# A change to a kernel

A Trainium2 kernel in raw Bass. Each change is traced through the code before it is run; then its result is given, and at the end why.

## The inputs

From the reference program:

~~~python
D_MODEL = 1024
BATCH = 1
SEQ = 512
DEPTH = 2
DEC_BATCH = 8
DEC_SEQ = 1
PAST_LEN = 4096
PAGE_SIZE = 128
CHUNK = 128
A_GROUPS = 4
D_A = D_MODEL // 2
A_GROUP_DIM = D_A // A_GROUPS
D_B = D_MODEL // 2
CONV_B_WIDTH = 3
D_C = D_MODEL // 2
CONV_C_WIDTH = 31
N_BRANCHES = 3
D_BR = D_MODEL // 2
D_IN = 2 * D_A + 3 * D_B + 2 * D_C + N_BRANCHES * D_MODEL
N_KEYS = 128
N_EXPERTS = N_KEYS * N_KEYS
PEER_HEADS = 8
PEER_TOPK = 16
D_KEY = 256
D_KEY_HALF = D_KEY // 2
PEER_BLOCK = 128
EPS = 1e-6
kernel_name = "gated_branch_chunkmlp_shortconv_conformer_peer_decode"
_drawn_inputs = setup_inputs
def setup_inputs(seed: int = 0) -> dict:
    key = jax.random.key(seed)
    ks = jax.random.split(key, 30)
    f32 = jnp.float32
    nrm = lambda k, shape, s: jax.random.normal(k, shape, f32) * s
    return {
        "x_prompt": nrm(ks[0], (BATCH, SEQ, D_MODEL), 1.0),
        "x_sample": nrm(ks[1], (DEC_BATCH, DEC_SEQ, D_MODEL), 1.0),
        "c_prompt": nrm(ks[2], (BATCH, D_MODEL), 1.0),
        "c_sample": nrm(ks[3], (DEC_BATCH, D_MODEL), 1.0),
        "state_conv_b": nrm(ks[4], (DEPTH, DEC_BATCH, CONV_B_WIDTH - 1, D_B), 0.5),
        "state_conv_c": nrm(ks[5], (DEPTH, DEC_BATCH, CONV_C_WIDTH - 1, D_C), 0.5),
        "norm_g": 1.0 + nrm(ks[6], (DEPTH, 2, D_MODEL), 0.1),
        "final_g": 1.0 + nrm(ks[7], (D_MODEL,), 0.1),
        "ada_w": nrm(ks[8], (DEPTH, D_MODEL, 6 * D_MODEL), 0.5 * D_MODEL ** -0.5),
        "ada_b": nrm(ks[9], (DEPTH, 6 * D_MODEL), 0.05),
        "w_in": nrm(ks[10], (DEPTH, D_MODEL, D_IN), D_MODEL ** -0.5),
        "ln_a_g": 1.0 + nrm(ks[11], (DEPTH, D_A), 0.1),
        "ln_a_b": nrm(ks[12], (DEPTH, D_A), 0.1),
        "w_spatial": nrm(ks[13], (DEPTH, A_GROUPS, CHUNK, CHUNK), CHUNK ** -0.5),
        "b_spatial": 1.0 + nrm(ks[14], (DEPTH, A_GROUPS, CHUNK), 0.1),
        "conv_b_w": nrm(ks[15], (DEPTH, CONV_B_WIDTH, D_B), CONV_B_WIDTH ** -0.5),
        "conv_c_w": nrm(ks[16], (DEPTH, CONV_C_WIDTH, D_C), CONV_C_WIDTH ** -0.5),
        "conv_c_b": nrm(ks[17], (DEPTH, D_C), 0.1),
        "ln_c_g": 1.0 + nrm(ks[18], (DEPTH, D_C), 0.1),
        "ln_c_b": nrm(ks[19], (DEPTH, D_C), 0.1),
        "w_branch": nrm(ks[20], (DEPTH, N_BRANCHES, D_BR, D_MODEL), D_BR ** -0.5),
        "w_out": nrm(ks[21], (DEPTH, D_MODEL, D_MODEL), D_MODEL ** -0.5),
        "peer_w_query": nrm(ks[22], (DEPTH, D_MODEL, PEER_HEADS * D_KEY), D_MODEL ** -0.5),
        "peer_sub_keys": nrm(ks[23], (DEPTH, PEER_HEADS, 2, N_KEYS, D_KEY_HALF), D_KEY_HALF ** -0.5),
        "peer_u": nrm(ks[24], (DEPTH, N_EXPERTS, D_MODEL), D_MODEL ** -0.5),
        "peer_v": nrm(ks[25], (DEPTH, N_EXPERTS, D_MODEL), PEER_HEADS ** -0.5),
    }
def setup_inputs(seed=0):
    import zlib
    import numpy as np
    out = dict(_drawn_inputs(seed))
    spreads = {}
    factors = {'b_spatial': 2.833, 'ln_c_g': 2.865, 'ln_c_b': 3.403}
    for name, (base, spread) in spreads.items():
        noise = np.random.default_rng([zlib.crc32(name.encode()), seed]).standard_normal(out[name].shape)
        drawn = base * np.exp(spread * noise) if base else spread * noise
        out[name] = __import__('jax').numpy.asarray(drawn.astype(out[name].dtype))
    for name, factor in factors.items():
        out[name] = (out[name] * factor).astype(out[name].dtype)
    return out
~~~

## The kernel

This version passes the check below. Parts that the changes do not touch are left out, as marked.

~~~python
from contextlib import ExitStack
import concourse.bass as bass
from concourse import mybir
F32 = mybir.dt.float32
F32R = mybir.dt.float32r
U32 = mybir.dt.uint32
ALU = mybir.AluOpType
ACT = mybir.ActivationFunctionType
AX_X = mybir.AxisListType.X
P = 128
D = 1024
KC = D // P
SEQ = 512
NS = 8
T = SEQ + NS
HT = T // 2
H1P = SEQ - HT
NC = 1 + NS
DEPTH = 2
BC = 4
WB, WC = 3, 31
EPS = 1e-6
NMOD = 6 * KC
# ... lines 24 to 28 left out
RT_TOK, RT_N = 98, 4
ROUTED = RT_N + 1
# ... lines 31 to 36 left out
ROWS = 5
NEG = -3.0e38
T_V, T_U, T_B, T_C, T_BB, T_BR, T_O, T_Q, T_EU, T_ED = 0, 4, 8, 16, 24, 28, 64, 72, 88, 216
NT = T_ED + NBLK
RAW_PER_SLOT = NT // 4
MIX, FIRST_UP = 5, HP // 4
MIXED = MIX * FIRST_UP
def mixed_tile(p):
    i, s = divmod(p, MIX)
# ... lines 46 to 51 stand in the diff
TILE_STEP = {4 * FIRST_BATCHES + n: (0, w) for n, w in enumerate(OWN_STEPS)}
for _l in range(1, DEPTH):
    TILE_STEP |= {4 * BATCHES * _l + n: (_l - 1, w) for n, w in enumerate(NEXT_STEPS)}
    TILE_STEP |= {4 * BATCHES * _l + len(NEXT_STEPS) + n: (_l, w) for n, w in enumerate((GAP_1,) * 4 + OWN_STEPS[4:])}
assert len(OWN_STEPS) + len(NEXT_STEPS) == NMOD and sorted(TILE_STEP) == list(range(4 * FIRST_BATCHES, NMOD * DEPTH))
# ... lines 57 to 95 left out
        self.eng, self.sem, self.n = eng, sem, 0
    def do(self, ins):
        ins.then_inc(self.sem, 1)
        self.n += 1
    def settle(self):
        self.eng.wait_ge(self.sem, self.n)
    def link(self, ins):
        self.do(ins)
        self.settle()
# ... lines 105 to 110 left out
def build(nc, stream, x_t, c_t, final_g, ada_params, params, hist_b, hist_c, sub_keys,
# ... lines 112 to 115 left out
    rows_v = stream.rearrange("l n p k m -> (l n p) (k m)")
    hid_elems = hid_tok.rearrange("p j t -> (p j t)").unsqueeze(1)
    stream = stream.rearrange("l n p k m -> (l n) p k m")
    with ExitStack() as ctx:
        def sb(stack, name, shape, dt=F32):
            return stack.enter_context(nc.sbuf_tensor(name, shape, dt))
        def sem(name):
            return ctx.enter_context(nc.semaphore(name))
        raw = sb(ctx, "raw", [P, 4, KC, P])
        w_hi = sb(ctx, "w_hi", [P, 4, KC, P], F32R)
        w_lo = sb(ctx, "w_lo", [P, 4, KC, P], F32R)
        a_hi = sb(ctx, "a_hi", [P, KC * T], F32R)
        a_lo = sb(ctx, "a_lo", [P, KC * T], F32R)
# ... lines 129 to 135 stand in the diff
        fin_g = sb(ctx, "fin_g", [P, KC])
        ident = sb(ctx, "ident", [P, P])
        ones = sb(ctx, "ones", [P, P])
        iota_f = sb(ctx, "iota_f", [P, P])
        eps_t = sb(ctx, "eps_t", [P, 1])
        root_of_one = sb(ctx, "root_of_one", [P, 1])
        own_row = sb(ctx, "own_row", [P, 1])
        base_v = sb(ctx, "base_v", [P, 1])
        tmp8 = sb(ctx, "tmp8", [P, NS])
        first = ExitStack()
        cond = sb(first, "cond", [P, KC, NC])
# ... lines 147 to 174 left out
        cin = sb(early, "cin", [P, BC, WB - 1 + SEQ])
        cin_s = sb(early, "cin_s", [P, BC, NS, WB])
        prod_s = sb(early, "prod_s", [P, BC, NS, WB])
        fac = sb(early, "fac", [P, 2, T])
# ... lines 179 to 184 stand in the diff
        y_hi = sb(late, "y_hi", [P, BC, T], F32R)
        y_lo = sb(late, "y_lo", [P, BC, T], F32R)
        late.close()
        trunk.close()
        peer = ExitStack()
        rows = sb(peer, "rows", [P, ROWS, D])
        acc_tok = sb(peer, "acc_tok", [P, D])
# ... lines 192 to 242 left out
        third.close()
        peer.close()
        pg = ctx.enter_context(nc.psum_tensor("pg", [P, 2, 2, 512], F32))
# ... lines 246 to 252 stand in the diff
        keys_in = sem("keys_in")
        consts = sem("consts")
        passed = sem("passed")
        silu_ready = sem("silu_ready")
        ada_used, ada_row_ready, ada_prod, mod_taken = (sem(n) for n in ("ada_used", "ada_row_ready", "ada_prod", "mod_taken"))
        sq_ready, sq_used = sem("sq_ready"), sem("sq_used")
        std_ready, nb_ready, hi_of_nb, a_part = (sem(n) for n in ("std_ready", "nb_ready", "hi_of_nb", "a_part"))
# ... lines 260 to 291 left out
        counts_from_one = [mod_taken, lo_ready, *pg_free, s_prod, s_copied, *hid_out, *g_out, g_free, rt_ready, rt_prod]
        counts_from_two = [g_prod]
        own_act, own_dve, own_pool = sem("own_act"), sem("own_dve"), sem("own_pool")
        def p_(name, rows=slice(0, P)):
            a, b = PAR[name]
            return par[rows, a:b]
        def act_chunk(t, k, h):
            return t[:, k * T + h * HT:k * T + (h + 1) * HT]
        def ring(hi, slot):
            return (w_hi if hi else w_lo)[:, slot]
        def gated_parts(g):
            if g % 2:
                return tuple(t[:, 0:4 * ND].rearrange("p (j t) -> p j t", j=4) for t in (a_hi, a_lo))
# ... lines 305 to 307 left out
        def bank(d):
            return pg[:, d // 2, d % 2] if d < 4 else pm[:, d - 4]
        gate_parts = pm[:, :, :].rearrange("p b (t z j) -> p j z (b t)", t=2, z=2)
# ... lines 311 to 315 left out
        first_tiles = [raw[:, :, :, :], *(t[:, 0:4 * KC * P].rearrange("p (s k m) -> p s k m", s=4, k=KC) for t in (
            merged[:, :, :].rearrange("p k t -> p (k t)"), ys[:, :, :, :].rearrange("p b c t -> p (b c t)"))), last_first[:, :, :, :]]
        gap_tiles = [t[:, 0:KC * P].rearrange("p (k m) -> p k m", k=KC) for z in range(2) for t in (
# ... lines 319 to 325 stand in the diff
        @block.sync
        def _(sp):
            for count in counts_from_one:
                sp.sem_inc(count, 1)
            for count in counts_from_two:
# ... lines 331 to 342 stand in the diff
            for l in range(DEPTH):
                if l == 0:
                    sp.dma_start(fin_g[:, :], final_g).then_inc(fin_in, 16)
                    sp.wait_ge(ada_used, 4)
                for s in range(4):
                    if l:
                        sp.wait_ge(lo_ready, l * NT + (s - 3) + 1)
                    load(l, NMOD + s, s)
                with sp.Fori(1, T_Q // 4) as i:
                    for s in range(4):
                        sp.wait_ge(lo_ready, l * NT + i * 4 + (s - 3) + 1)
                        load(l, i * 4 + (NMOD + s), s)
                for n in range(T_Q, T_EU + 8):
                    sp.wait_ge(lo_ready, l * NT + (n - 3) + 1)
                    load(l, NMOD + (mixed_tile(n - T_Q) if n < T_Q + MIXED else n), n % 4)
                with sp.Fori(0, NBLK // 4) as i:
                    for s in range(4):
                        sp.wait_ge(lo_ready, l * NT + i * 4 + (T_EU + 8 + s - 3) + 1)
                        load(l, i * 4 + (NMOD + T_EU + 8 + s), s)
                        sp.wait_ge(hid_ready, l * NBLK + i * 4 + (s + 1))
                        sp.dma_start(hidden_dram[:, bass.ds(i * 4 + s, 1), :].rearrange("p o t -> p (o t)"), hid[:, s, 0:ND]).then_inc(hid_out[s], 16)
                        sp.dma_start(hid_tok[:, bass.ds(i * 4 + s, 1), :].rearrange("p o t -> p (o t)"), hid[:, s, ND:T]).then_inc(hid_out[s], 16)
                with sp.Fori((T_ED + 8) // 4, NT // 4) as i:
                    for s in range(4):
                        sp.wait_ge(lo_ready, l * NT + i * 4 + (s - 3) + 1)
                        load(l, i * 4 + (NMOD + s), s)
            for k in range(KC):
                sp.wait_ge(y_fin, k + 1)
                sp.dma_start(y_out[:, k, :], x[:, k, :]).then_inc(y_done, 16)
            sp.wait_ge(y_done, KC * 16)
        @block.gpsimd
        def _(pool):
            own = Steps(pool, own_pool)
# ... lines 376 to 381 stand in the diff
            own.settle()
            own.do(pool.affine_select(out=ident[:, :], in_=ident[:, :], compare_op=ALU.not_equal, fill=1.0,
                                      base=0, pattern=[[-1, P]], channel_multiplier=1))
# ... lines 385 to 390 stand in the diff
                if l:
                    pool.wait_ge(x_upd, l * KC)
                    pool.wait_ge(x_smp, l)
# ... lines 394 to 400 left out
                if l == 0:
                    pool.wait_ge(ada_used, 4 * FIRST_BATCHES)
# ... lines 403 to 428 left out
                own.link(pool.tensor_scalar(ys[:, 2, c, 0:SEQ], glu[:, c, 0:SEQ], w_c[:, c, 0:1],
                                            p_("conv_c_b")[:, c:c + 1], ALU.mult, ALU.add))
                for k in range(1, WC):
                    own.link(pool.tensor_scalar(pool_tmp[:, :], glu[:, c, k:k + SEQ], w_c[:, c, k:k + 1], None, ALU.mult))
                    own.link(pool.tensor_tensor(ys[:, 2, c, 0:SEQ], ys[:, 2, c, 0:SEQ], pool_tmp[:, :], ALU.add))
# ... lines 434 to 439 left out
                def gather_row(k):
                    pool.wait_ge(row_used, l * PICKS + (k + 1))
                    pool.sem_inc(passed, 1)
                    pool.indirect_dma_start(rows[:, k % ROWS, :], None, rows_v, bass.IndirectOffsetOnAxis(ap=at_v[:, k:k + 1], axis=0)
# ... lines 444 to 471 left out
        def _(act):
            own = Steps(act, own_act)
            def split(l, q, k):
                s = k % 4
                act.wait_ge(raw_in[s], (l * RAW_PER_SLOT + q + (1 + k // 4)) * 16)
                act.copy(ring(True, s), raw[:, s]).then_inc(hi_ready, 1)
# ... lines 478 to 483 left out
            def square(l, base, n):
                k = n if base else UPDATE_ORDER[n]
                if n >= 2:
                    act.wait_ge(sq_used, l * (2 * KC) + (base * KC + n - 1))
                if l and base == 0:
                    act.wait_ge(x_upd, (l - 1) * KC + n + 1)
                    if n == 0:
                        act.wait_ge(x_smp, l)
                act.activation(sq[:, n % 2, :], x[:, k, :], ACT.Square).then_inc(sq_ready, 1)
            def std(l, base, scale):
                act.wait_ge(sq_used, l * (2 * KC) + (base + 1) * KC)
                for h in range(2):
                    act.activation(rstd[:, h * HT:(h + 1) * HT], pm[:, h, 0:HT], ACT.Sqrt, bias=eps_t[:, 0:1], scale=scale).then_inc(std_ready, 1)
            def prepare_roots():
# ... lines 498 to 505 stand in the diff
                z = RAW_TILES.index(g) % 2
                act.dma_start(ada_raw[:, z], stream[layer * (NMOD + NT) + n]).then_inc(ada_in[z], 16)
            def load_gap(l, n):
                act.sem_inc(passed, 1)
                act.dma_start(gap_tiles[n], stream[l * (NMOD + NT) + 4 * FIRST_BATCHES + n]).then_inc(gap_in, 16)
# ... lines 511 to 514 left out
            def ada_after(l, w):
                for b in batches_at(l, w):
                    ada_rows(b)
            def modulate(l, w):
                shift = 3 * KC * w
                nth = (l * 2 + w) * (KC + 1)
                def prompt(k, n):
                    act.wait_ge(nb_ready, nth + n)
                    act.activation(a_hi[:, k * T:k * T + SEQ], merged[:, k, 0:SEQ], ACT.Identity, bias=mod[:, shift + k, 0:1]
                                   ).then_inc(hi_of_nb, 1)
                prompt(0, 1)
                act.wait_ge(nb_ready, nth + 2)
                act.copy(samples(a_hi), merged[:, :, SEQ:T]).then_inc(hi_of_nb, 1)
                for k in range(1, KC):
                    prompt(k, k + 2)
# ... lines 530 to 549 stand in the diff
                    split(l, 0, 2)
                    split(l, 0, 3)
                else:
# ... lines 553 to 559 stand in the diff
                    for g in loads_first(l):
                        load_ada(g)
                own.restart()
                act.wait_ge(trunk_init, l + 1)
                for t in range(5):
# ... lines 565 to 568 left out
                    own.link(act.activation(v_tok[:, t, :], pm[:, t % 4, :], ACT.Gelu_apprx_tanh))
# ... lines 570 to 594 left out
                for c in range(BC):
# ... lines 596 to 602 left out
                    if c == 0:
                        act.wait_ge(vt_prod, l + 1)
                        for g in range(BC):
                            own.do(act.copy(vs_t[:, g, :], pm[:, 0, g * P + P - NS:g * P + P]))
# ... lines 607 to 616 left out
                def merged_hi(ks):
                    for k in ks:
                        act.wait_ge(merged_ready, l * KC + (k + 1))
                        act.copy(a_hi[:, k * T:(k + 1) * T], merged[:, k, :]).then_inc(mhi_ready, 1)
# ... lines 621 to 705 left out
                def split_m(m):
                    act.wait_ge(raw_in[m % 4], (l * RAW_PER_SLOT + (1 + m // 4)) * 16)
                    act.copy(ring(True, m % 4), raw[:, m % 4]).then_inc(hi_ready, 1)
# ... lines 709 to 730 left out
                for block in range(FIRST_UP, NBLK):
# ... lines 732 to 738 left out
                    if block < G_FROM:
# ... lines 740 to 750 left out
                        if block == G_FROM - 1:
                            own.link(act.copy(g_hi[:, :], rt[:, 2, :]))
# ... lines 753 to 784 left out
            for n in range(KC):
                square(DEPTH, 0, n)
            std(DEPTH, 0, 1.0 / D)
        @block.vector
        def _(dve):
            own = Steps(dve, own_dve)
            tt = dve.tensor_tensor
            def split(l, m, s):
                dve.wait_ge(hi_ready, l * NT + m + 1)
                tt(ring(False, s), raw[:, s], ring(True, s).bitcast(F32), ALU.subtract).then_inc(lo_ready, 1)
# ... lines 795 to 801 left out
            def root(nth):
                for h in range(2):
                    dve.wait_ge(std_ready, nth * 2 + h + 1)
# ... lines 805 to 811 stand in the diff
                    dve.scalar_tensor_tensor(out=merged[:, k, 0:SEQ], in0=x[:, k, 0:SEQ], scalar=mod_scale[:, w, k, 0:1],
                                             in1=rstd[:, 0:SEQ], op0=ALU.mult, op1=ALU.mult).then_inc(nb_ready, 1)
                def low(k):
                    dve.wait_ge(hi_of_nb, nth + (k + 2 if k else 1))
                    dve.scalar_tensor_tensor(out=a_lo[:, k * T:k * T + SEQ], in0=merged[:, k, 0:SEQ], scalar=mod[:, at + k, 0:1],
                                             in1=a_hi[:, k * T:k * T + SEQ].bitcast(F32), op0=ALU.add, op1=ALU.subtract).then_inc(a_part, 1)
# ... lines 818 to 820 left out
                own.link(tt(of_samples, of_samples, mod_scale[:, w, :, 1:NC], ALU.mult))
                own.link(tt(of_samples, of_samples, mod[:, at:at + KC, 1:NC], ALU.add))
# ... lines 823 to 826 left out
                own.link(tt(samples(a_lo), of_samples, samples(a_hi).bitcast(F32), ALU.subtract))
                for k in range(KC):
                    low(k)
                    if k + 3 < KC:
# ... lines 831 to 836 stand in the diff
                dve.sem_inc(mod_taken, 1)
            def ada_taken(l, w):
                for b in batches_at(l, w - 2):
                    take_ada(b)
            def scale_of(l, w):
# ... lines 842 to 860 stand in the diff
                for t in range(5):
                    dve.wait_ge(v_gelu, l * 5 + (t + 1))
                    own.link(dve.bn_stats(v_stat[:, t, :], v_tok[:, t, :]))
# ... lines 864 to 870 left out
                for c in range(BC):
                    ada_taken(l, T_U + c)
                    for t in ((0, 1), (2, 3), (4,), ())[c]:
                        own.do(dve.tensor_scalar(v_tok[:, t, :], v_tok[:, t, :], v_mv[:, t, 0:1], v_rstd[:, t:t + 1],
                                                 ALU.subtract, ALU.mult))
                    own.settle()
                    if c >= 2:
                        wide = p_(("ln_a_g", "ln_a_b")[c - 2]).unsqueeze(1).to_broadcast([P, 5, 512])
                        own.link(tt(v_tok[:, :, :], v_tok[:, :, :], wide, (ALU.mult, ALU.add)[c - 2]))
# ... lines 880 to 900 left out
                def conv_b(c):
                    own.link(dve.tensor_scalar(ys[:, 0, c, 0:SEQ], cin[:, c, 0:SEQ], w_b[:, c, 0:1], None, ALU.mult))
                    for k in range(1, WB):
                        own.link(dve.scalar_tensor_tensor(out=ys[:, 0, c, 0:SEQ], in0=cin[:, c, k:k + SEQ], scalar=w_b[:, c, k:k + 1],
                                                          in1=ys[:, 0, c, 0:SEQ], op0=ALU.mult, op1=ALU.add))
                def conv_b_samples():
# ... lines 907 to 909 left out
                    for c in range(BC):
                        own.do(dve.tensor_reduce(ys[:, 0, c, SEQ:T], prod_s[:, c], AX_X, ALU.add))
# ... lines 912 to 983 left out
                for b in range(3):
                    for step in range(12):
                        n = T_BR + 12 * b + step
                        if not (step < 4 or 6 <= step < 10):
# ... lines 988 to 1001 left out
                            for d in (2 * q, 2 * q + 1) if b else ():
                                own.link(tt(merged[:, d, :], merged[:, d, :], sig[:, d % 4, :], ALU.add))
# ... lines 1004 to 1008 left out
                        if step == 2:
                            dve.wait_ge(yhi_ready, l * 3 + (b + 1))
                            own.link(tt(y_lo[:, :, :], ys[:, b, :, :], y_hi[:, :, :].bitcast(F32), ALU.subtract))
# ... lines 1012 to 1027 left out
                for k in range(KC):
                    gate = mod[:, 2 * KC + k, :]
                    take(l, M_O + k + 1)
                    own.do(tt(tmp8[:, :], pg[:, k % 2, 1, H1P:HT], gate[:, 1:NC], ALU.mult))
                    for h, a, b_, ta, tb in PARTS:
                        own.do(dve.scalar_tensor_tensor(out=x[:, k, ta:tb], in0=pg[:, k % 2, h, a:b_], scalar=gate[:, 0:1],
                                                        in1=x[:, k, ta:tb], op0=ALU.mult, op1=ALU.add))
                    own.settle()
                    own.link(tt(x[:, k, SEQ:T], x[:, k, SEQ:T], tmp8[:, :], ALU.add))
                    release(k)
                    dve.sem_inc(x_mid, 1)
                    split(l, T_O + 4 + k, k % 4)
# ... lines 1040 to 1045 stand in the diff
                    scale_of(l + 1, 0)
                own.restart()
                def tops_of(l, i, s):
                    dve.wait_ge(s_copied, l * HP + i * 4 + (s + 1) + 1)
                    dve.sem_inc(passed, 1)
                    tiles = [(t, slice(0, RT_TOK if t < RT_N else P)) for t in range(ROUTED)]
                    for t, r in tiles:
                        own.do(dve.max(pick_v[r, s, t, 0:8], score[r, s % 2, t, :]))
                    own.settle()
                    for t, r in tiles:
# ... lines 1056 to 1059 left out
                    for t, r in tiles:
                        own.do(dve.max(pick_v[r, s, t, 8:16], score_r[r, t, :]))
                    own.settle()
                    for t, r in tiles:
# ... lines 1064 to 1081 left out
                def route_piece(t, k):
# ... lines 1083 to 1093 left out
                    if k == 0:
                        v = of_tile(top_v)
                        own.link(tt(cand[r].rearrange("p h (a b) -> p h a b", a=TOPK),
                                    v[:, :, 0, :].unsqueeze(3).to_broadcast(shape), v[:, :, 1, :].unsqueeze(2).to_broadcast(shape), ALU.add))
# ... lines 1098 to 1150 left out
                def take_gates(n):
                    dve.wait_ge(gate_hi_taken, l * NSUB + (n + 1))
                    to = gates_of(n)
# ... lines 1154 to 1161 left out
                def gated_lo(g):
                    hi, lo = gated_parts(g)
# ... lines 1164 to 1166 left out
                def add_row(k):
# ... lines 1168 to 1171 left out
                    else:
                        dve.wait_ge(row_used, l * PICKS + k + ROWS)
                        dve.scalar_tensor_tensor(out=acc_tok[:, :], in0=v, scalar=coef[:, k:k + 1], in1=acc_tok[:, :],
                                                 op0=ALU.mult, op1=ALU.add).then_inc(row_used, 1)
# ... lines 1176 to 1216 left out
                if l + 1 < DEPTH:
                    split(l + 1, 0, 0)
                    split(l + 1, 1, 1)
                    own.do(dve.tensor_scalar(base_v[:, :], base_v[:, :], float((NMOD + NT) * P), None, ALU.add))
                for n, d in enumerate(UPDATE_ORDER):
                    dve.wait_ge(down_done, l * KC + n + 1)
                    dve.scalar_tensor_tensor(out=x[:, d, 0:SEQ], in0=bank(d)[:, 0:SEQ], scalar=mod[:, 5 * KC + d, 0:1],
                                             in1=x[:, d, 0:SEQ], op0=ALU.mult, op1=ALU.add).then_inc(x_upd, 1)
                    if n == 1:
                        dve.wait_ge(smp_prod, l + 1)
                        own.link(tt(tmp64[:, :, :], pm[:, 0, 0:KC * 32].rearrange("p (d t) -> p d t", d=KC)[:, :, 32 - NS:32],
                                    mod[:, 5 * KC:6 * KC, 1:NC], ALU.mult))
                        own.link(tt(x[:, :, SEQ:T], x[:, :, SEQ:T], tmp64[:, :, :], ALU.add))
# ... lines 1230 to 1232 left out
            root(2 * DEPTH)
# ... lines 1234 to 1237 left out
        def _(pe):
            def both(outs, w, a, first, last):
# ... lines 1240 to 1242 left out
                for h in range(2):
                    mm = pe.matmul(outs[h], w[1], a[h][0], start=False, stop=last)
                return mm
# ... lines 1246 to 1249 left out
            def chunk(k, h):
                return act_chunk(a_hi, k, h), act_chunk(a_lo, k, h)
            def product(parity, s, rhs, ks=range(KC)):
                outs = [pg[:, parity, h, 0:HT] for h in range(2)]
                for n, k in enumerate(ks):
                    mm = both(outs, (w_hi[:, s, k, :], w_lo[:, s, k, :]), [rhs(n, h) for h in range(2)], n == 0, n == len(ks) - 1)
                mm.then_inc(prod, 1)
            def square_sum(l, base, k):
                pe.wait_ge(sq_ready, l * (2 * KC) + (base * KC + k + 1))
                for h in range(2):
# ... lines 1260 to 1270 stand in the diff
                if in_gap(g):
                    pe.wait_ge(gap_in, g // NMOD * 64)
                    tile = gap_tiles[s]
# ... lines 1274 to 1277 left out
                if s == 0:
                    pe.wait_ge(mod_taken, b)
                for k in range(KC):
                    mm = pe.matmul(ada_bank(b)[0:NC, s * P:(s + 1) * P], cond_silu[:, k, :], tile[:, k, :],
                                   start=k == 0, stop=k == KC - 1)
                mm.then_inc(ada_used, 1)
            def ada_turn(b):
# ... lines 1285 to 1291 stand in the diff
                    ada_turn(b)
# ... lines 1293 to 1307 stand in the diff
                    for n in range(KC):
                        square_sum(l, 0, n)
                    ada_step(l, GAP_1)
                def v_parts(t, k):
                    t0 = t * P if t < 4 else T - P
                    tok = slice(k * T + t0, k * T + t0 + P)
                    hi, lo = w_hi[:, :, k, :], w_lo[:, :, k, :]
                    out = pm[:, t % 4, :]
                    pe.matmul(out, a_hi[:, tok], hi, start=k == 0, stop=False)
# ... lines 1317 to 1322 stand in the diff
                    for t in range(4):
                        mm = v_parts(t, k)
                        if k == KC - 1:
                            mm.then_inc(v_prod, 1)
                ada_step(l, GAP_1 + 1)
                pe.wait_ge(v_gelu, l * 5 + 1)
                for k in range(KC):
                    mm = v_parts(4, k)
                mm.then_inc(prod, 4)
# ... lines 1332 to 1335 left out
                for w in range(T_U, T_C):
                    weights(l, w)
                    if w == T_U + 1:
                        pe.wait_ge(mod_taken, l * BATCHES + FIRST_BATCHES + (2 if l else 1))
# ... lines 1340 to 1344 left out
                pe.wait_ge(mod_taken, l * BATCHES + (FIRST_BATCHES + 3) + 1)
                for g in range(BC):
                    mm = pe.transpose(pm[:, 0, g * P:(g + 1) * P], v_tok[:, 4, g * P:(g + 1) * P], ident[:, :])
                mm.then_inc(vt_prod, 1)
                for g in (1, 2, 3):
                    for c in range(4):
                        mm = pe.matmul(pm[:, g, c * P:(c + 1) * P], v_tok[:, c, g * P:(g + 1) * P],
                                       p_("w_s")[:, g * P:(g + 1) * P], start=True, stop=True)
                    mm.then_inc(mix_prod, 1)
# ... lines 1354 to 1359 left out
                for c in range(4):
                    mm = pe.matmul(pm[:, 0, c * P:(c + 1) * P], v_tok[:, c, 0:P], p_("w_s")[:, 0:P], start=True, stop=True)
                mm.then_inc(mix_prod, 1)
# ... lines 1363 to 1369 left out
                for b in range(3):
                    for step in range(12):
# ... lines 1372 to 1391 left out
                        if b == 1 and step == 6:
                            pe.wait_ge(conv_ready, l + 1)
                            for c in range(BC):
                                for h in range(2):
                                    mm = pe.matmul(pm[:, h, 0:HT], ones[:, :], ys[:, 2, c, h * HT:(h + 1) * HT], start=c == 0, stop=c == BC - 1)
                            mm.then_inc(c_sum, 1)
                        if b == 1 and step == 9:
                            pe.wait_ge(mod_taken, (l + 1) * BATCHES + 1)
                            for c in range(BC):
                                pe.wait_ge(c_sq, l * BC + (c + 1))
                                for h in range(2):
                                    mm = pe.matmul(pm[:, 2 + h, 0:HT], ones[:, :], sq[:, c % 2, h * HT:(h + 1) * HT], start=c == 0, stop=c == BC - 1)
                                mm.then_inc(c_sqsum, 1)
                for ks in (range(4), range(4, 6), range(6, KC)):
                    for s in range(2):
# ... lines 1407 to 1409 left out
                        for k in ks:
                            pe.wait_ge(mlo_ready, l * KC + k + 1)
                            mm = both([pg[:, s, h, 0:HT] for h in range(2)], (w_hi[:, s, k, :], w_lo[:, s, k, :]),
                                      [chunk(k, h) for h in range(2)], k == 0, k == KC - 1)
                        if ks[-1] == KC - 1:
                            mm.then_inc(prod, 1)
# ... lines 1416 to 1430 left out
                def scores(l, i, s):
# ... lines 1432 to 1438 left out
                    pe.matmul(pm[:, b + 1, 0:P], q_t[:, s % 2, ND:T], k, start=True, stop=True).then_inc(s_prod, 1)
# ... lines 1440 to 1442 left out
                for k in range(KC):
                    pe.wait_ge(a_part, l * (2 * KC) + KC + k + 1)
                    for s in range(2):
                        mm = both([pg[:, s, h, 0:HT] for h in range(2)], (w_hi[:, s, k, :], w_lo[:, s, k, :]),
                                  [chunk(k, h) for h in range(2)], k == 0, k == KC - 1)
                        if k == KC - 1:
                            mm.then_inc(prod, 1)
                ada_step(l, GAP_2 + 1)
                scores(l, 0, 0)
                if l + 1 < DEPTH:
                    pe.wait_ge(mod_taken, (l + 1) * BATCHES + FIRST_BATCHES + 1)
# ... lines 1454 to 1464 left out
                def gates(l, i, n):
# ... lines 1466 to 1468 left out
                    for t in range(GS):
                        mm = pe.matmul(pm[:, t // 2, t % 2 * 2 * P:(t % 2 + 1) * 2 * P].rearrange("p (z j) -> p z j", z=2),
                                       one_i[:, n % 2, t, :], one_j[:, n % 2, :, t, :], start=True, stop=True)
                    mm.then_inc(g_prod, 1)
                for k in range(FIRST_UP, FIRST_UP + PIECES):
                    up(l, 0, k)
                for i in range(RT_N):
# ... lines 1476 to 1479 left out
                    for c in range(3):
                        mm = pe.transpose(pm[:, 0, c * RT_TOK:(c + 1) * RT_TOK], picked[0:RT_TOK, c, :], ident[0:RT_TOK, 0:RT_TOK])
                    mm.then_inc(rt_prod, 1)
# ... lines 1483 to 1496 left out
                def turn_samples(l):
                    pe.wait_ge(x_upd, l * KC + 1)
                    for d in range(KC):
                        mm = pe.transpose(pm[:, 0, d * 32:(d + 1) * 32], acc_tok[P - 32:P, d * P:(d + 1) * P], ident[P - 32:P, P - 32:P])
                    mm.then_inc(smp_prod, 1)
                def down_block(l, i, j, b, first=False, last=False):
# ... lines 1503 to 1505 left out
                    hi, lo = gated_parts(b)
                    if last:
                        pe.wait_ge(row_used, (l + 1) * PICKS + ROWS)
                    for d in UPDATE_ORDER:
# ... lines 1510 to 1514 left out
                        mm = pe.matmul(out, w_lo[:, j, d, :], hi[:, j, :], start=False, stop=last)
# ... lines 1516 to 1519 left out
                    mm.then_inc(prod, 1)
# ... lines 1521 to 1538 left out
def _lay_out(i, np):
    L = DEPTH
    def tiles(w):
# ... lines 1542 to 1547 left out
    stream = np.empty((L, NMOD + NT, P, KC, P), np.float32)
# ... lines 1549 to 1595 left out
def kernel(**inputs):
# ... lines 1597 to 1606 left out
    def rows(a):
# ... lines 1608 to 1612 left out
~~~

## The check

Each version is built for the chip and then run in the instruction-level simulator with its race detector on. The run must end, and the outputs must be finite and agree with the reference within bounds. A version can fail by a data race, a semaphore race, a deadlock, NaN or inf, wrong values, a read of memory that it has not written, or a refusal by the build. The simulator fills memory that was never written with NaN and refuses most reads of bytes that still belong to an earlier tile. The race detector takes semaphore waits and drains, with what follows from them, as order. Queue order serves between TensorE's matmuls and transposes, except in the row-tile case below; on another engine it does not order a compute instruction's write after an earlier compute instruction's read, whatever the distance. It also counts as data races, when nothing orders them, two engines on one PSUM bank and 32-partition quadrant, reads included; two matmuls from different row tiles of one tiling mode into one bank and quadrant; and two Pool instructions in which different Q7 cores both read or both write the same 16 partitions, the cores being counted from each operand's start partition. A wait on an engine's compute instruction covers its earlier compute instructions. Most reads of SBUF or PSUM bytes last written under another tensor's name are refused, padding included.

## Change 1, to the kernel above

~~~diff
--- before.py
+++ after.py
@@ -46,6 +46,7 @@
     return T_Q + 4 * i + s if s < 4 else T_EU + i
 BATCHES = NMOD // 4
 FIRST_BATCHES = 2 * KC // 4
+FIRST_ORDER = (2, 3, 0, 1)
 OWN_STEPS = (3, 3, 4, 5, *range(6, 14), *range(T_BB, T_BR), *range(T_BR, T_BR + 16))
 GAP_1, GAP_2 = T_V + 1, T_O + KC
 NEXT_STEPS = (*range(T_BR + 24, T_O + 2), GAP_2, GAP_2)
@@ -129,7 +130,7 @@
         x = sb(ctx, "x", [P, KC, T])
         par = sb(ctx, "par", [P, NPAR])
         ada_par = sb(ctx, "ada_par", [P, DEPTH, NMOD + 2 * KC])
-        ada_row = sb(ctx, "ada_row", [NC, 512])
+        ada_row = sb(ctx, "ada_row", [2 * NC, 512])
         cond_silu = sb(ctx, "cond_silu", [P, KC, NC])
         mod = sb(ctx, "mod", [P, NMOD, NC])
         mod_scale = sb(ctx, "mod_scale", [P, 2, KC, NC])
@@ -179,6 +180,9 @@
         early.close()
         ada_first = ExitStack()
         last_first = sb(ada_first, "last_first", [P, 4, KC, P])
+        past_hist = sb(ada_first, "past_hist", [P, 712])
+        c_parts = sb(ada_first, "c_parts", [P, KC, P], F32R)
+        both_parts = sb(ada_first, "both_parts", [2 * NC, NC])
         ada_first.close()
         late = ExitStack()
         sig = sb(late, "sig", [P, BC, T])
@@ -246,7 +250,8 @@
         pm = ctx.enter_context(nc.psum_tensor("pm", [P, 4, 512], F32))
         raw_in = [sem(f"raw_in{s}") for s in range(4)]
         cond_in, x_in, fin_in, ada_par_in = sem("cond_in"), sem("x_in"), sem("fin_in"), sem("ada_par_in")
-        first_in = [sem(f"first_in{b}") for b in range(FIRST_BATCHES)]
+        first_in = [sem(f"first_in{b}") for b in range(FIRST_BATCHES + 2)]
+        first_hi_ready, first_lo_ready = sem("first_hi_ready"), sem("first_lo_ready")
         ada_in = [sem("ada_in0"), sem("ada_in1")]
         gap_in = sem("gap_in")
         par_in = sem("par_in")
@@ -319,7 +324,12 @@
             hid_in01[:, z].rearrange("p j t -> p (j t)"), gate_in01[:, z].rearrange("p b x -> p (b x)"))]
         def in_gap(g):
             return TILE_STEP.get(g, (0, 0))[1] == GAP_1
+        def first_parts(b):
+            parts = (w_hi, w_lo) if b == 2 else (t[:, 0:4 * KC * P].rearrange("p (s k m) -> p s k m", s=4, k=KC) for t in (a_hi, a_lo))
+            return tuple(t[:, :, :, :] for t in parts)
         def ada_bank(b):
+            if b < FIRST_BATCHES:
+                return pm[:, FIRST_ORDER[b]]
             return pg[:, 1, 0] if in_gap(4 * b) else pm[:, 2 + b % 2]
         PARTS = ((0, 0, HT, 0, HT), (1, 0, H1P, HT, SEQ))
         block = ctx.enter_context(nc.Block())
@@ -331,12 +341,16 @@
                 sp.sem_inc(count, 2)
             sp.sem_inc(row_used, ROWS)
             sp.dma_start(cond[:, :, :], c_t).then_inc(cond_in, 16)
-            for b in range(FIRST_BATCHES):
-                sp.dma_start(first_tiles[b], stream[4 * b:4 * b + 4].rearrange("n p k m -> p n k m")).then_inc(first_in[b], 16)
+            sp.dma_start(x[:, :, :], x_t).then_inc(x_in, 16)
+            for b, n in enumerate(FIRST_ORDER):
+                tiles = stream[4 * n:4 * n + 4].rearrange("n p k m -> p n k m")
+                if b < 2:
+                    sp.dma_start(first_tiles[b], tiles).then_inc(first_in[b], 16)
+                else:
+                    for h in range(2):
+                        sp.dma_start(first_tiles[b][:, 2 * h:2 * h + 2], tiles[:, 2 * h:2 * h + 2]).then_inc(first_in[2 * b - 2 + h], 16)
                 if b == 0:
                     sp.dma_start(ada_par[:, :, :], ada_params).then_inc(ada_par_in, 16)
-                if b == 1:
-                    sp.dma_start(x[:, :, :], x_t).then_inc(x_in, 16)
             def load(l, r, s):
                 sp.dma_start(raw[:, s], stream[bass.ds(l * (NMOD + NT) + r, 1)].rearrange("o p k m -> p (o k) m")
                              ).then_inc(raw_in[s], 16)
@@ -376,6 +390,7 @@
             own.do(pool.memset(ident[:, :], 0.0))
             own.do(pool.memset(ones[:, :], 1.0))
             own.do(pool.memset(eps_t[:, :], EPS))
+            own.do(pool.memset(c_parts[:, :, :].bitcast(F32), 0.0))
             own.do(pool.memset(base_v[:, :], float((NMOD + T_ED) * P)))
             own.do(pool.iota(iota_u[:, :], pattern=[[1, P]], base=0, channel_multiplier=0))
             own.do(pool.iota(own_row_u[:, :], pattern=[[0, 1]], base=0, channel_multiplier=1))
@@ -385,6 +400,7 @@
             own.do(pool.tensor_copy(iota_f[:, :], iota_u[:, :]))
             own.do(pool.tensor_copy(own_row[:, :], own_row_u[:, :]))
             own.settle()
+            own.link(pool.tensor_tensor(both_parts[:, :], ident[0:2 * NC, 0:NC], ident[0:2 * NC, NC:2 * NC], ALU.add))
             pool.sem_inc(consts, 1)
             own.restart()
             for l in range(DEPTH):
@@ -498,8 +514,14 @@
                 act.activation(root_of_one[:, 0:1], ones[:, 0:1], ACT.Sqrt)
             def ada_rows(b):
                 act.wait_ge(ada_used, 4 * (b + 1))
-                own.link(act.copy(ada_row[:, :], ada_bank(b)[0:NC, :]))
+                if 0 < b < FIRST_BATCHES:
+                    act.wait_ge(ada_prod, b)
+                rows = 2 * NC if b in (2, 3) else NC
+                own.link(act.copy(ada_row[0:rows, :], ada_bank(b)[0:rows, :]))
                 act.sem_inc(ada_row_ready, 1)
+            def first_hi(b, j):
+                act.wait_ge(first_in[2 * b - 2 + j // 2], 16)
+                act.copy(first_parts(b)[0][:, j], first_tiles[b][:, j]).then_inc(first_hi_ready, 1)
             def load_ada(g):
                 layer, n = divmod(g, NMOD)
                 act.sem_inc(passed, 1)
@@ -530,20 +552,26 @@
             act.wait_ge(cond_in, 16)
             act.wait_ge(consts, 1)
             own.link(act.activation(cond_silu[:, :, :], cond[:, :, :], ACT.Silu))
+            own.link(act.copy(c_parts[:, :, 0:NC], cond_silu[:, :, :]))
             act.sem_inc(silu_ready, 1)
             own.restart()
             for l in range(DEPTH):
                 if l == 0:
+                    act.wait_ge(x_in, 16)
+                    for n in range(KC):
+                        square(l, 0, n)
+                    std(l, 0, 1.0 / D)
+                    ada_rows(0)
+                    for j in range(4):
+                        first_hi(2, j)
+                    first_hi(3, 0)
+                    first_hi(3, 1)
+                    ada_rows(1)
+                    first_hi(3, 2)
+                    first_hi(3, 3)
                     for g in loads_first(0):
                         load_ada(g)
-                    ada_rows(0)
-                    ada_rows(1)
-                    act.wait_ge(x_in, 16)
-                    for n in range(4):
-                        square(l, 0, n)
                     ada_rows(2)
-                    for n in range(4, KC):
-                        square(l, 0, n)
                     split(l, 0, 0)
                     split(l, 0, 1)
                     ada_rows(3)
@@ -553,7 +581,7 @@
                     prepare_roots()
                     for n in range(KC):
                         square(l, 0, n)
-                std(l, 0, 1.0 / D)
+                    std(l, 0, 1.0 / D)
                 modulate(l, 0)
                 ada_after(l, GAP_1)
                 if l:
@@ -805,7 +833,6 @@
                     own.do(dve.reciprocal(rstd[:, h * HT:(h + 1) * HT], rstd[:, h * HT:(h + 1) * HT]))
                 own.settle()
             def norm(l, w):
-                root(l * 2 + w)
                 at = 3 * KC * w
                 nth = (l * 2 + w) * (KC + 1)
                 def scaled(k):
@@ -831,6 +858,8 @@
                         scaled(k + 3)
             def take_ada(b):
                 layer, n = divmod(b, BATCHES)
+                if b < FIRST_BATCHES:
+                    n = FIRST_ORDER[b]
                 dve.wait_ge(ada_prod, b + 1)
                 own.link(tt(mod[:, 4 * n:4 * n + 4, :], ada_bank(b)[:, 0:4 * NC].rearrange("p (m c) -> p m c", c=NC),
                             spread(ada_par[:, layer, 4 * n:4 * n + 4], NC, 4), ALU.add))
@@ -842,19 +871,34 @@
                 at = KC + 3 * KC * w
                 own.link(dve.tensor_scalar(mod_scale[:, w], mod[:, at:at + KC, :], 1.0, None, ALU.add))
                 own.link(tt(mod_scale[:, w], mod_scale[:, w], spread(ada_par[:, l, NMOD + w * KC:NMOD + (w + 1) * KC], NC, KC), ALU.mult))
+            def first_lo(b, j):
+                dve.wait_ge(first_hi_ready, 4 * (b - 2) + j + 1)
+                hi, lo = first_parts(b)
+                tt(lo[:, j], first_tiles[b][:, j], hi[:, j].bitcast(F32), ALU.subtract).then_inc(first_lo_ready, 1)
             dve.wait_ge(consts, 1)
+            dve.wait_ge(silu_ready, 1)
+            own.link(tt(c_parts[:, :, NC:2 * NC], cond_silu[:, :, :], c_parts[:, :, 0:NC].bitcast(F32), ALU.subtract))
+            dve.sem_inc(silu_ready, 1)
             dve.wait_ge(ada_par_in, 16)
             for l in range(DEPTH):
                 if l == 0:
-                    for b in range(FIRST_BATCHES - 1):
-                        take_ada(b)
+                    root(0)
+                    take_ada(0)
+                    for j in range(4):
+                        first_lo(2, j)
+                    take_ada(1)
+                    scale_of(l, 0)
+                    for j in range(4):
+                        first_lo(3, j)
                     split(l, 0, 0)
                     split(l, 1, 1)
-                    take_ada(FIRST_BATCHES - 1)
-                    scale_of(l, 0)
+                    take_ada(2)
+                    take_ada(3)
                     dve.wait_ge(x_in, 16)
                 split(l, 2, 2)
                 split(l, 3, 3)
+                if l:
+                    root(l * 2)
                 norm(l, 0)
                 ada_taken(l, GAP_1 + 2)
                 own.restart()
@@ -1040,6 +1084,7 @@
                     ada_taken(l, T_O + k)
                 own.restart()
                 scale_of(l, 1)
+                root(l * 2 + 1)
                 norm(l, 1)
                 ada_taken(l, GAP_2 + 2)
                 if l + 1 < DEPTH:
@@ -1260,11 +1305,18 @@
                     mm = pe.matmul(pm[:, h, 0:HT], ones[:, :], sq[:, k % 2, h * HT:(h + 1) * HT], start=k == 0, stop=k == KC - 1)
                 mm.then_inc(sq_used, 1)
             def first_ada(b):
-                pe.wait_ge(first_in[b], 16)
-                if b >= 2:
-                    pe.wait_ge(mod_taken, b)
-                for k in range(KC):
-                    mm = pe.matmul(ada_bank(b)[0:NC, :], cond_silu[:, k, :], first_tiles[b][:, :, k, :], start=k == 0, stop=k == KC - 1)
+                if b < 2:
+                    pe.wait_ge(first_in[b], 16)
+                    for k in range(KC):
+                        mm = pe.matmul(ada_bank(b)[0:NC, :], cond_silu[:, k, :], first_tiles[b][:, :, k, :], start=k == 0, stop=k == KC - 1)
+                else:
+                    pe.wait_ge(std_ready, 2)
+                    for h in range(2):
+                        pe.wait_ge(first_lo_ready, 4 * (b - 2) + 2 * h + 2)
+                        out = ada_bank(b)[:, 2 * h * P:2 * (h + 1) * P].rearrange("p (s m) -> p s m", s=2)
+                        for k in range(KC):
+                            for z, w in enumerate(first_parts(b)):
+                                mm = pe.matmul(out, c_parts[:, k, :], w[:, 2 * h:2 * h + 2, k, :], start=k + z == 0, stop=k + z == KC)
                 mm.then_inc(ada_used, 4)
             def ada_tile(g):
                 b, s = divmod(g, 4)
@@ -1285,7 +1337,11 @@
                 pe.wait_ge(ada_row_ready, b + 1)
                 pe.sem_inc(passed, 1)
                 for s in range(4):
-                    mm = pe.transpose(ada_bank(b)[:, s * NC:(s + 1) * NC], ada_row[:, s * P:(s + 1) * P], ident[0:NC, 0:NC])
+                    to = ada_bank(b)[:, s * NC:(s + 1) * NC]
+                    if b in (2, 3):
+                        mm = pe.matmul(to, ada_row[:, s * P:(s + 1) * P], both_parts[:, :], start=True, stop=True)
+                    else:
+                        mm = pe.transpose(to, ada_row[0:NC, s * P:(s + 1) * P], ident[0:NC, 0:NC])
                 mm.then_inc(ada_prod, 1)
             def ada_step(l, w):
                 for b in batches_at(l, w - 1):
@@ -1293,15 +1349,19 @@
                 for g in tiles_at(l, w):
                     ada_tile(g)
             pe.wait_ge(consts, 1)
-            pe.wait_ge(silu_ready, 1)
+            pe.wait_ge(silu_ready, 2)
             for l in range(DEPTH):
                 if l == 0:
-                    for b in range(FIRST_BATCHES):
-                        first_ada(b)
-                        ada_turn(b)
-                        if b in (1, 2):
-                            for n in range(4 * b - 4, 4 * b):
-                                square_sum(l, 0, n)
+                    for n in range(KC):
+                        square_sum(l, 0, n)
+                    first_ada(0)
+                    first_ada(1)
+                    ada_turn(0)
+                    first_ada(2)
+                    ada_turn(1)
+                    first_ada(3)
+                    ada_turn(2)
+                    ada_turn(3)
                 else:
                     pe.wait_ge(x_upd, (l - 1) * KC + 2)
                     pe.wait_ge(x_smp, l)
@@ -1317,6 +1377,8 @@
                     pe.matmul(out, a_hi[:, tok], lo, start=False, stop=False)
                     return pe.matmul(out, a_lo[:, tok], hi, start=False, stop=k == KC - 1)
                 weights(l, 3)
+                if l == 0:
+                    pe.wait_ge(mod_taken, FIRST_BATCHES + 1)
                 pe.wait_ge(std_ready, l * 4 + 2)
                 for k in range(KC):
                     pe.wait_ge(a_part, l * (2 * KC) + k + 1)
~~~

### Trace

1. Hunks in order.
   - `FIRST_ORDER = (2, 3, 0, 1)` is added.
   - `ada_row` grows to 18 rows.
   - `past_hist`, `c_parts` and `both_parts` join `ada_first`.
   - `first_in` has six semaphores; `first_hi_ready` and `first_lo_ready` are new.
   - `first_parts` aliases `w_hi/w_lo` or `a_hi/a_lo`. `ada_bank` maps batches 0..3 to `pm` banks 2, 3, 0, 1.
   - SP loads `x` earlier and splits batches 2 and 3 in halves.
   - Pool clears `c_parts` and forms `both_parts`.
   - ACT gets a new `ada_rows` wait, `first_hi`, and a new layer-0 order with `std` first.
   - DVE gets `first_lo`, a `c_parts` low half, `root` taken out of `norm`, and a reordered take.
   - PE gets a float32r product for batches 2 and 3, a folding matmul, a new order and a `mod_taken` wait.

2. Placement. `ada_first` starts where `early` and `late` start. Its bytes are 16384 for `last_first`, 2848 for `past_hist`, 4096 for `c_parts` and 36 for `both_parts`, 23364 in all. `late` holds 3 × 8320 = 24960, so the peak does not rise and anything live beside `late` is clear. Is part of `early` written while `c_parts` is live? The early history loads are in lines left out. `cin_s`, which takes history, is followed by `prod_s` (384) and `fac` (4160); the printed Pool line `pool.wait_ge(ada_used, 4 * FIRST_BATCHES)` holds the later writes until 16. No printed line puts an early write on `c_parts`.

3. Loads. Batch 0 reads stream tiles 8..11 into `raw`, batch 1 tiles 12..15 into `merged`. Batch 2 reads tiles 0..3 into `ys` with `first_in[2]`, `first_in[3]`. Batch 3 reads tiles 4..7 into `last_first` with `first_in[4]`, `first_in[5]`. `first_hi(3, 3)` waits on index 2·3−2+1 = 5. Indices and counts (one DMA each, 16) agree.

4. Constants. The `c_parts` memset precedes `consts`; ACT waits `consts` before its copy to columns 0..8. DVE waits `silu_ready` 1, writes columns 9..17, then raises it to 2. Could the wait for 1 be met by another increment? DVE's own comes after that wait, so only ACT's meets it. PE waits 2. Columns 18..127 are zero, so no stationary byte is unwritten. The memset goes through a float32 view of a float32r tensor; whether the builder objects to an unrounded producer is something the Trainium skill does not say, and zero is exact either way.

5. `both_parts` is read from `ident` after `own.settle()`, all three operands starting at partition 0, so cores match. Row r has a one in column r for r < 9, in column r−9 for 9..17. The fold `ada_row.T @ both_parts` sums the high and low rows: K=18, M=128, N=9, into columns 9s..9s+8. Correct.

6. Float32r product. For h=0, `out` is columns 0..255, for h=1 256..511. Sixteen matmuls each: start only at k=0,z=0; stop only at k=7,z=1 (sum 8). Does the h=1 start spoil h=0? The PSUM page says `first_mm` clears bits over the bank, not data, and group h=0 is closed by then. Values survive. Both activation parts meet both weight parts, so precision is near float32.

7. PSUM order. PE runs eight `square_sum` into banks 0 and 1, then batch 0 into bank 2 and batch 1 into bank 3. ACT's `std` reads banks 0 and 1 meanwhile, which are different banks. `first_ada(2)` writes bank 0 only after `pe.wait_ge(std_ready, 2)`, both halves read. `ada_turn(0)` overwrites bank 2 after `ada_row_ready` 1, raised past `own.link`. DVE reads it after `ada_prod` 1, and PE does not return to bank 2 until batch 4, whose `mod_taken` wait of 4 needs takes 0..2 (start 1). The v product uses all four banks; `FIRST_BATCHES + 1` = 5 means all four takes are over, including bank 1.

8. `ada_row` reuse. Batch 1's product now precedes turn 0, so `ada_used` 8 no longer covers the earlier transpose. The line `act.wait_ge(ada_prod, b)` closes that: b=1 needs turn 0, b=2 turn 1, b=3 turn 2. For b=4, `ada_used` 20 comes after turn 3 on PE. Batches 2 and 3 copy 18 rows before the 18-row read, so no row is unwritten.

9. Weight aliases. `first_hi(2)` fills `w_hi`. The ring's `split(l, 0, 0)` writes it after `ada_rows(2)`, which waits `ada_used` 12, hence after PE's last read. DVE's low write follows `hi_ready`, raised by that split. SP overwrites `raw` after `ada_used` 4. `a_hi` holds 4160 elements against 4096; ACT rewrites it after `ada_rows(3)` (16), and DVE rewrites `a_lo` after `take_ada(3)` (`ada_prod` 4). `merged`, read by batch 1, is rewritten by DVE even later. `ys` and `last_first` are read by ACT and DVE before `first_lo_ready` 8, which precedes `ada_used` 16.

10. Semaphore thresholds. `first_lo(3, 3)` waits `first_hi_ready` 8, of 8. PE's batch 2 waits `first_lo_ready` 2 and 4, batch 3 waits 6 and 8; DVE issues in that order. Each wait covers earlier DVE instructions and, through DVE's wait, the ACT high copy.

11. Can the new order lock?
    - DVE: root, take 0 (turn 0), low 2, take 1 (turn 1), scale, low 3, splits, takes 2 and 3.
    - PE: squares, products 0 and 1, turn 0, product 2 (low 2), turn 1, product 3 (low 3), turns 2 and 3.
    - ACT: squares, std, rows 0, high 2, half of high 3, rows 1, the rest, rows 2 (`ada_used` 12, `ada_prod` 2), two splits, rows 3.

    Turn 1 needs rows 1, which needs only product 1 and turn 0. Product 3 needs low 3, which needs turn 1, already issued. Rows 2 precedes the splits DVE waits for before take 2, while PE's turn 2 needs only rows 2. No cycle appears.

12. Values. `scale_of(0, 0)` reads `mod` chunks 8..15; takes 0 and 1 write n=2 and n=3, exactly those. Takes 2 and 3 write 0..7, the shifts, before `norm`. ACT's modulation reads them after `nb_ready`, which DVE raises later. `root(0)` runs early, and no later printed write to `rstd` precedes `norm`. Layer 1 calls `root(2)` at the old place, and `root(l * 2 + 1)` precedes `norm(l, 1)`. `std` moved into the layer-1 arm still runs once per layer.

13. Weighing. No fault follows from the printed lines. The riskiest access is the reuse of `ada_row` and `w_hi` under the reordered PE stream, closed by `act.wait_ge(ada_prod, b)` and by `ada_rows(2)` before the splits. Left open are the bytes of `c_parts` against `early` tiles in omitted lines and the float32 memset of a float32r operand. The forecast is a pass.

Verdict before the run: it passes the check (chance of passing: 80 in 100).

### Result

The version passed the check. It also gave the right result on a Trainium2 chip.

## Why change 1 passed

A near version failed with a data race:

~~~text
RaceCondition: Single-core race (core 0)
WRITE(ada_row) without proper synchronization with prior op READ(ada_row) which is PE instruction #33, but this WRITE is only synchronized with PE instructions through #32.
Prior Instruction I-18044 :  PE Matmult out=[dt.float32@pm_set+1024:[[2048, 128], [1, 9]]] in=[dt.float32@ident_set:[[128, 9], [1, 9]], dt.float32@ada_row_set:[[512, 9], [1, 128]]] start_tensor_calc=True stop_tensor_calc=True is_transpose=True tile_size=(32, 128) tile_position=(0, 0) 
Current Instruction I-3521 : ACT TensorCopy wait:S[ada_used]>=8 out=[dt.float32@ada_row_set:[[512, 9], [1, 512]]] in=[dt.float32@pm_set+1536:[[2048, 9], [1, 512]]]  update:S[own_act]++1
~~~

From that version to this one:

~~~diff
--- before.py
+++ after.py
@@ -515,4 +515,6 @@
             def ada_rows(b):
                 act.wait_ge(ada_used, 4 * (b + 1))
+                if 0 < b < FIRST_BATCHES:
+                    act.wait_ge(ada_prod, b)
                 rows = 2 * NC if b in (2, 3) else NC
                 own.link(act.copy(ada_row[0:rows, :], ada_bank(b)[0:rows, :]))
~~~

The change sends PE through `first_ada(0)`, `first_ada(1)` and only then `ada_turn(0)`. The increment that brings `ada_used` to 8 now comes before the transposes that read batch 0's `ada_row`. `ada_rows(1)` waits for that 8 and then overwrites the same tile.

The near version's message shows the gap. PE instructions 1 to 32 are eight `square_sum` calls of two matmuls (16), then `first_ada(0)` (8) and `first_ada(1)` (8). Number 33 is the first transpose of `ada_turn(0)`, writing `pm` at 1024 (bank 2) and reading `ada_row`. ACT's copy, from `pm` at 1536 (bank 3), had waited only for `ada_used` 8, so it was ordered only through number 32.

The deciding rule, from the message and the stated check, is that a wait on an engine's compute instruction covers its compute instructions up to the increment it meets, not later ones. The line `act.wait_ge(ada_prod, b)` supplies the missing order: `ada_prod` reaches 1 on the last transpose of `ada_turn(0)`, 2 after turn 1, 3 after turn 2. The old loop ran `ada_turn(b)` before the next `first_ada`, so `ada_used` alone protected the tile there. From batch 4 on, `ada_used` 20 again follows turn 3. This version also gave the right result on the chip.

The trace in hindsight. The forecast was right, and step 8 decided it: it named the broken cover of `ada_used` 8 and the line that restores it.

Step 7 has a false statement: "PE does not return to bank 2 until batch 4". The v product writes all four `pm` banks, bank 2 included, before batch 4's tiles at step 3; `pe.wait_ge(mod_taken, FIRST_BATCHES + 1)`, a wait for 5, orders it after the takes, as the same step goes on to say.

Step 9 says that `merged` is rewritten "even later" than `a_hi` and `a_lo`. In `norm` the DVE writes to `merged` come first: ACT's `a_hi` write waits for the `nb_ready` they raise, and the `a_lo` write follows that. The reuse is safe all the same, because `norm` runs after `take_ada(3)`, hence after batch 1's product.

Step 2 rested on left-out early-tile lines and step 4 left the float32 memset of `c_parts` open. The result settles that the build accepts that memset and that the checker found no fault in the placement.

To carry over. When producer products are issued ahead of the turn that reads a shared staging tile, recount which instruction raises the semaphore that the tile's next writer waits for, and check that it comes after the last read of the tile.
